# A change to a kernel

A Trainium2 kernel in raw Bass. Each change is traced through the code before it is run; then its result is given, and at the end why.

## The inputs

From the reference program:

~~~python
D_MODEL = 1024
BATCH = 1
SEQ = 512
DEPTH = 2
DEC_BATCH = 8
DEC_SEQ = 1
PAST_LEN = 4096
PAGE_SIZE = 128
N_MIXERS = 2
N_S5 = (DEPTH + 1) // 2
N_HG = DEPTH // 2
S5_GROUP = 16
S5_GROUPS = D_MODEL // S5_GROUP
S5_STATE = 64
S5_DT_MIN = 0.001
S5_DT_MAX = 0.1
HG_DK = 128
HG_HEADS = D_MODEL // HG_DK
HG_DV = D_MODEL // HG_HEADS
HG_WIDTH = HG_HEADS * HG_DK
HG_CHUNK = 64
N_MEM = 256
MEM_HEADS = 4
MEM_HD = D_MODEL // MEM_HEADS
FFN_DIM = 2816
EPS = 1e-6
kernel_name = "hybrid_s5_hgrn2_macaron_memxattn_step"
~~~

The reference program's inputs, by name, type and shape:

~~~text
x_prompt: float32 [1, 512, 1024]
x_sample: float32 [8, 1, 1024]
mem_prompt: float32 [1, 256, 1024]
state_s5_re: float32 [1, 8, 64, 64]
state_s5_im: float32 [1, 8, 64, 64]
state_hgrn: float32 [1, 8, 8, 128, 128]
cache_mem_k: float32 [2, 8, 256, 4, 256]
cache_mem_v: float32 [2, 8, 256, 4, 256]
ffn1_norm: float32 [2, 1024]
ffn1_w_in: float32 [2, 1024, 5632]
ffn1_w_out: float32 [2, 2816, 1024]
mix_norm: float32 [2, 1024]
xattn_norm: float32 [2, 1024]
mem_norm: float32 [2, 1024]
xattn_w_q: float32 [2, 1024, 1024]
xattn_w_kv: float32 [2, 1024, 2048]
xattn_w_o: float32 [2, 1024, 1024]
ffn2_norm: float32 [2, 1024]
ffn2_w_in: float32 [2, 1024, 5632]
ffn2_w_out: float32 [2, 2816, 1024]
s5_a_re: float32 [1, 64, 64]
s5_a_im: float32 [1, 64, 64]
s5_log_dt: float32 [1, 64]
s5_b_re: float32 [1, 64, 64, 16]
s5_b_im: float32 [1, 64, 64, 16]
s5_c_re: float32 [1, 64, 16, 64]
s5_c_im: float32 [1, 64, 16, 64]
s5_d: float32 [1, 64, 16]
s5_w_glu: float32 [1, 1024, 2048]
hg_w_in: float32 [1, 1024, 4096]
hg_lb_logits: float32 [2, 1024]
hg_norm: float32 [1, 128]
hg_w_out: float32 [1, 1024, 1024]
final_norm: float32 [1024]
~~~

## The kernel

This version passes the check below. Parts that the changes do not touch are left out, as marked.

~~~python
import math
import numpy as np
import concourse.bass as bass
from concourse import mybir
F32 = mybir.dt.float32
F32R = mybir.dt.float32r
I32 = mybir.dt.int32
ALU = mybir.AluOpType
ACT = mybir.ActivationFunctionType
AX = mybir.AxisListType
P = 128
D = 1024
KD = D // P
SEQ = 512
NS = 8
NT = SEQ + NS
HT = NT // 2
TF = SEQ // 2
TR = NT - TF
DEPTH = 2
FFN = 2816
FH = FFN // P // 2
# ... lines 23 to 37 left out
class Chain:
    def __init__(self, eng, sem):
        self.eng, self.sem, self.n, self.off = eng, sem, 0, 0
# ... lines 41 to 47 left out
    def done(self, turns):
# ... lines 49 to 53 left out
class Groups:
    def __init__(self, groups, filled, emptied, banks=4):
        self.groups, self.filled, self.emptied, self.banks = groups, filled, emptied, banks
    def before(self, q, engine):
        return sum(g[2] == engine for g in self.groups[:q])
# ... lines 59 to 71 left out
    def emptied_of(self, eng, what, a):
        q = self.at(what, a)
        eng.wait_ge(self.emptied[self.groups[q][2]], self.before(q + 1, self.groups[q][2]))
    def first(self, what):
        return next(q for q, g in enumerate(self.groups) if g[0] == what)
    def at(self, what, a):
        return next(q for q, g in enumerate(self.groups) if g[:2] == (what, a))
    def after(self, what):
        return 1 + max(q for q, g in enumerate(self.groups) if g[0] == what)
def streams():
    out = []
    for block, layer in BLOCKS:
        if block in ("ffn1", "ffn2"):
            for half in range(2):
                out += [(f"{block}_in{half}", layer, FH, KD), (f"{block}_out{half}", layer, 4, FH)]
        elif block == "s5":
            out += [("glu", layer, 8, KD)]
        elif block == "hgrn":
            out += [("hg_in", layer, 2 * HH, KD), ("hg_out", layer, 4, KD)]
# ... lines 91 to 93 left out
LAST = {"ffn1": "ffn1_out1", "ffn2": "ffn2_out1", "s5": "glu", "hgrn": "hg_out", "xattn": "xo"}
FIRST = {"ffn1": "ffn1_in0", "ffn2": "ffn2_in0", "hgrn": "hg_in", "xattn": "xq"}
def trunk_kernel(nc, i_, o_):
    ST = streams()
    first_pair, at_pair = {}, 0
    for name, layer, pairs, _ in ST:
# ... lines 100 to 104 left out
    norm_of = {(FIRST[b], l): r for r, (b, l) in enumerate(BLOCKS) if b in FIRST}
    norm_after = {(LAST[b], l): r + 1 for r, (b, l) in enumerate(BLOCKS)}
    split_norms = [r for r, (b, l) in enumerate(BLOCKS) if b in FIRST]
    gain_after = {k: r for k, r in norm_after.items() if r in split_norms}
    def at(name, shape, dtype, offset):
        return nc.alloc_sbuf_tensor_at(name, shape, dtype, offset=offset)
# ... lines 111 to 115 left out
    FRONT, REAR = TF * 4, 1152
    o_ah = off; off += 2 * KD * (FRONT + REAR)
    o_al = o_ah + KD * (FRONT + REAR)
    o_eps = off - (REAR - TR * 4)
    o_hid = off
    off += 2 * FH * (FRONT + REAR)
    CH = FH * P * 4
# ... lines 123 to 130 left out
    assert off <= nc.sbuf_usable_end, (off, nc.sbuf_usable_end)
    assert o_ah % 256 == 0 and o_hid % 256 == 0 and o_wh % 256 == 64 and o_wl % 256 == 64
    def split_tokens(name, kt, offset):
        step = kt * FRONT
        front = [at(f"{name}_front_{e}", [P, kt, TF], F32R, offset + e * step) for e in range(2)]
        offset += 2 * step
        rear = [at(f"{name}_rear_{e}", [P, kt, REAR // 4], F32R, offset + e * kt * REAR)[:, :, 0:TR] for e in range(2)]
        return tuple((front[e], rear[e]) for e in range(2))
    xT = at("xT", [P, KD, NT], F32, o_x)
    a_hi, a_lo = split_tokens("a", KD, o_ah)
    raw = at("raw", [P, 2, FH, P], F32, o_raw)
    w_hi = at("w_hi", [P, 2, FH, P], F32R, o_wh)
    w_lo8 = at("w_lo8", [P, 2, KD, P], F32R, o_wl)
    FREE_LOW = 2 * KD - FH
    w_lo11 = [at(f"w_lo11_{j}", [P, FH, P], F32R, o_wl + j * (2 * KD - FH) * P * 4) for j in range(2)]
    f_hi, f_lo = split_tokens("f", FH, o_hid)
# ... lines 147 to 152 stand in the diff
    eps = at("eps", [P, 2], F32, o_eps)
    spare = eps[:, 1:2]
    vec = at("vec", [P, NVEC], F32, o_const + 1024)
# ... lines 156 to 163 left out
    assert s == o_zeros
    kT = [at(f"kT{l}", [P, KD, NM], F32, o_kv + l * 16384) for l in range(DEPTH)]
    vM = [at(f"vM{l}", [P, 2, D], F32, o_kv + l * 16384 + 8192) for l in range(DEPTH)]
    xin = at("xin", [P, 4, D], F32, o_hid)
    xsin = at("xsin", [NS, D], F32, o_hid + 16384)
    vrows = at("vrows", [P, P], F32, o_hid + 28672)
    x_sum = at("x_sum", [P, 8], F32, o_hid + 29184)
    x_dev = at("x_dev", [P, 8], F32, o_hid + 29216)
    x_inv = at("x_inv", [P, 8], F32, o_hid + 29248)
    x_sq = [at(f"x_sq{u}", [P, D], F32, offset) for u, offset in enumerate(
        (o_tmp + 3 * TILE, o_tmp + 5 * TILE, o_tmp + TILE, o_hid + 20480, o_hid + 24576))]
    mT = at("mT", [P, KD, NM], F32, o_kv)
    min_ = at("min_", [P, 2, D], F32, o_kv + 8192)
# ... lines 177 to 190 left out
           for l in range(DEPTH)]
    kst = [[at(f"kst{l}{e}", [P, 2, P], F32, (o_wh + e * CH + rest, o_kv + 10240 + 1024 * e)[l]) for e in range(2)]
           for l in range(DEPTH)]
# ... lines 194 to 200 stand in the diff
           for q in range(7)] for l in range(DEPTH)]
    K_SLOT = [v if v < 12 else v - 4 for v in range(2 * NS)]
# ... lines 203 to 212 stand in the diff
    nmx = at("nmx", [P, 8, 2], F32, c); c += 64
# ... lines 214 to 220 stand in the diff
    hgK = [at(f"hgK{e}", [P, NT], F32, c + e * TILE) for e in range(2)]; c += 2 * TILE
    hgV = [at(f"hgV{e}", [P, NT], F32, c + e * TILE) for e in range(2)]; c += 2 * TILE
    hgG = [at(f"hgG{e}", [P, NT], F32, c + e * TILE) for e in range(2)]; c += 2 * TILE
# ... lines 224 to 233 left out
    assert c <= o_kv + 12288
    hS = at("hS", [P, NHC, P], F32, o_kv + 12288)
    lvl = [at(f"lvl{u}", [P, SEQ], F32, o_hid + KD * HTILE + 2048 * u) for u in range(len(LEVELS))]
    assert KD * HTILE + 2048 * len(LEVELS) <= FH * HTILE
    hO = at("hO", [P, KD, HTILE // 4], F32, o_hid + FH * HTILE)[:, :, 0:NT]
    c = o_hid + (FH + KD) * HTILE
# ... lines 240 to 242 left out
    assert c <= o_hid + 2 * FH * HTILE
# ... lines 244 to 249 left out
    assert c <= o_zeros + 512
    sX = at("sX", [UC, SG // 2, CS, SC], F32, o_hid)
    sY = at("sY", [YC, 4, CS, P], F32, o_hid)
    sFH = at("sFH", [P, 2, NJ, 1 + UC], F32, o_hid + 16384)
# ... lines 254 to 270 left out
    assert c <= o_s0 + 33408
# ... lines 272 to 283 left out
    assert c <= o_al
    rotR = at("rotR", [P, NJ // 2, 1 + UC], F32, o_ah)
    rotC = [at(f"rotC{h}", [P, NJ // 2, NC], F32, (o_al + 12288, o_hid + 37120)[h]) for h in range(2)]
    rotS = [at(f"rotS{h}", [P, NJ // 2, NC], F32, (o_tmp + 5 * TILE, o_hid + 41216)[h]) for h in range(2)]
# ... lines 288 to 294 left out
    u32 = at("u32", [P, KD, NT], F32, o_al)
# ... lines 296 to 303 left out
    yout = at("yout", [P, 4, D], F32, o_hid)
    ysout = at("ysout", [NS, D], F32, o_hid + 16384)
    lin = nc.alloc_psum_tensor("lin", [P, 2, 2, 512], F32)
    mis = nc.alloc_psum_tensor("mis", [P, 4, 512], F32)
    def lflat(j):
        return lin[:, j].rearrange("p a n -> p (a n)")[:, 512 - TF:512 + TR]
    def lpart(j, half):
        return lin[:, j, 1, 0:TR] if half else lin[:, j, 0, 512 - TF:512]
    COLS = (slice(0, TF), slice(TF, NT))
    def low_weights(n, j):
        return w_lo11[j][:] if ST[n][3] == FH else w_lo8[:, j]
# ... lines 315 to 318 left out
    def sem(name):
        return nc.alloc_semaphore(name)
# ... lines 321 to 330 left out
    squares_done = sem("squares_done")
    sums_done = sem("sums_done")
    root_done = sem("root_done")
# ... lines 334 to 339 stand in the diff
    s5_rows, s5_bin, s5_cin, s5_small = sem("s5_rows"), sem("s5_bin"), sem("s5_cin"), sem("s5_small")
    s5_sin, s5_phase, s5_square, s5_inverse = sem("s5_sin"), sem("s5_phase"), sem("s5_square"), sem("s5_inverse")
    s5_packed, row_scale = sem("s5_packed"), sem("row_scale")
# ... lines 343 to 354 left out
    for l in range(DEPTH):
        xa.append(dict(fill=sem(f"xa_fill{l}"), void={"dve": sem(f"xa_void_dve{l}"), "act": sem(f"xa_void_act{l}")},
                       max=sem(f"xa_max{l}"), prob=sem(f"xa_prob{l}"), pv=sem(f"xa_pv{l}"), o_hi=sem(f"xa_o_hi{l}")))
# ... lines 358 to 381 left out
    def weights(n, i, j):
        name, layer, _, kt = ST[n]
        if name[:3] == "ffn" and name[4:7] == "_in":
            half = int(name[7])
            w, c = i_[f"ffn{name[3]}_w_in"][layer], (i + half * FH) * P + j * FFN
        elif name[:3] == "ffn":
            half = int(name[8])
            w = i_[f"ffn{name[3]}_w_out"][layer][half * FH * P:(half + 1) * FH * P, :]
            c = (2 * i + j) * P
        elif name == "glu":
            return i * P, i_["s5_w_glu"][0].rearrange("(k p) (a n) -> p k a n", p=P, a=2)[:, :, 1 - j, :]
        elif name == "hg_in":
            w, c = i_["hg_w_in"][0], i // 2 * P + (2 + j if i % 2 else 1 - j) * D
        elif name == "hg_out":
# ... lines 396 to 403 left out
    def over_pairs(eng, n, body, hook=None):
        name, layer, pairs, _ = ST[n]
# ... lines 406 to 416 left out
    def chunk_after(n, j, last):
        if j == 0 or not last:
            return n
        return n + 1 if n + 1 < len(ST) and ST[n + 1][0] != "glu" else None
    def late_low(n, j, last):
        after = chunk_after(n, j, last)
        return after is not None and (ST[n][3] == FH or ST[after][3] == FH)
    LOW_PARTS = [n + 1 for n in range(len(ST) - 1) if ST[n][3] == FH and ST[n + 1][0] != "glu"]
    def hg_chunk(h, ahead):
        return number("hg_in", 1) if 2 * h + ahead < 2 * HH else number("hg_out", 1)
    def from_hidden(name):
        return FH if name[:3] == "ffn" and "_out" in name else KD if name in ("glu", "xo", "hg_out") else 0
    def hidden_before(n):
        return sum(from_hidden(s_[0]) for s_ in ST[:n])
    def number(name, layer=0):
        return next(n for n, s_ in enumerate(ST) if s_[:2] == (name, layer))
    def gate_base(n):
        per = {"ffn1_in0": FH, "ffn1_in1": FH, "ffn2_in0": FH, "ffn2_in1": FH, "hg_in": 2 * HH}
        return sum(per.get(s_[0], 0) for s_ in ST[:n])
# ... lines 436 to 448 left out
    KV_STEP = {("ffn1_in0", 1, i): i - 1 for i in range(1, FH)}
    KV_STEP.update({("ffn1_in1", 1, i): FH - 1 + i for i in range(KV - FH + 1)})
    LB_DIFF, LB_EXP, LB = (("ffn1_in1", 1, i) for i in (7, 8, 9))
    KV_OPEN, KV_CLOSE = ("ffn1_in0", 1, 0), ("ffn1_in1", 1, KV - FH + 1)
# ... lines 453 to 477 left out
    def rows_of(bank):
        return bank[:, 0:2 * P].rearrange("p (d h c) -> p h d c", d=2, h=MH)[:, :, :, 0:NS]
    XA_SCALE = 1.0 / math.sqrt(D // MH)
    made = []
    for h in range(HH + 2):
# ... lines 483 to 493 left out
        if 0 <= g < HH:
            made += [("D", (g, 0), "dve"), ("D", (g, 1), "dve"), ("B", (g, 0), "dve"), ("B", (g, 1), "dve")]
# ... lines 496 to 521 left out
    made += [("FU", q, "dve" if q % 2 else "act") for q in range(8)] + [("h0", 0, "dve")]
# ... lines 523 to 531 left out
        if u == 6:
            made += [("hs1", 0, "dve")]
    made += [("y", (7, e), "act") for e in range(2)]
# ... lines 535 to 540 stand in the diff
        if q + 1 == S5G.after("FU"):
            S5_ORDER += [("kv", c) for c in KV_AFTER[None]]
        if what == "Y" and a[1] == 1:
# ... lines 544 to 560 left out
    s5_norm = next((r for r, (b, l) in enumerate(BLOCKS) if b == "s5"), None)
    def times(eng, link, out_r, out_i, ar_, ai_, br_, bi_, tmp):
        link(eng.tensor_tensor(out_r, ar_, br_, ALU.mult))
        link(eng.tensor_tensor(tmp, ai_, bi_, ALU.mult))
        link(eng.tensor_tensor(out_r, out_r, tmp, ALU.subtract))
# ... lines 566 to 574 left out
    def table_part(eng, link, out, n, m, signs, j0, j1, tmp):
# ... lines 576 to 579 left out
        for e, sign in enumerate(signs):
# ... lines 581 to 584 left out
    with block:
        @block.sync
        def _(sp):
# ... lines 588 to 590 left out
            def keys(layer, f, b):
                v = NS * f + b
                sp.dma_start(kc[K_SLOT[v]][:], i_["cache_mem_k"][layer, b].rearrange("(t p) h d -> p t (h d)", p=P)
                             [:, :, f * (D // 2):(f + 1) * (D // 2)]).then_inc(keys_in[K_SLOT[v]], 16)
# ... lines 595 to 606 left out
            def caches(layer):
# ... lines 608 to 613 left out
                for b in range(4, NS):
                    G.emptied_of(sp, "B", (b - 4, 1))
                    keys(layer, 1, b)
                for b, last in ((5, 5), (6, 7)):
                    G.emptied_of(sp, "B", (last, 1))
# ... lines 619 to 621 left out
            def s5_parameters():
                sp.dma_start(min_[:], i_["mem_prompt"][0].rearrange("(t p) d -> p t d", p=P)).then_inc(mem_loaded, 16)
                for q, name in enumerate(("s5_a_re", "s5_a_im")):
# ... lines 625 to 646 left out
            def kv_load(l, c):
# ... lines 648 to 650 left out
                elif l == 0:
                    sp.wait_ge(lo_ready, 2 * first_pair["glu", 0] - 1 + c)
# ... lines 653 to 662 left out
            def s5_loads():
                sp.wait_ge(chunk_done, 2 * first_pair["ffn1_out1", 0])
                for part, name in enumerate(("state_s5_re", "state_s5_im")):
                    rows = i_[name][0].rearrange("b (j g) p -> (b j) (g p)", g=2)
                    for e in range(2):
                        sp.dma_start(hrow[:, part, e, :], rows[e * P:(e + 1) * P, :]).then_inc(s5_state_in, 16)
# ... lines 669 to 822 left out
        def _(pool):
# ... lines 824 to 844 left out
            def kv_low(l):
                for c in range(KV):
                    e, v = c % 2, KV * l + c
                    wait(pool, kv_lo, v)
                    if l == 0 and c == 0:
                        pool.wait_ge(chunk_done, 2 * first_pair["glu", 0])
                    pool.wait_ge(kv_hi, v + 1)
                    pool.tensor_tensor(kv_los[l][:, e, 0:KD, :], kv_raws[l][:, e, 0:KD, :],
                                       kv_his[l][:, e, 0:KD, :].bitcast(F32), ALU.subtract).then_inc(kv_lo, 1)
# ... lines 854 to 1086 left out
        def _(act):
            step = Chain(act, act_step)
            def split(p, j, n):
# ... lines 1090 to 1094 left out
                act.activation(w_hi[:, j, 0:kt, :], raw[:, j, 0:kt, :], ACT.Copy).then_inc(hi_ready, 1)
            def first_root():
# ... lines 1097 to 1110 left out
                act.activation(rstd[:, SEQ:NT], mis[:, 1, 0:NS], ACT.Copy).then_inc(root_done, 1)
            def root(r):
# ... lines 1113 to 1116 left out
                act.activation(two(t1[:]), mis[:, 0:2, 0:HT], ACT.Sqrt, bias=eps[:, 0:1],
                               scale=1.0 / D).then_inc(root_done, 1)
# ... lines 1119 to 1152 left out
            def kv_split(l, c):
# ... lines 1154 to 1157 left out
                else:
                    act.wait_ge(chunk_done, 2 * first_pair["ffn2_in0", 0] if l else 2 * first_pair["glu", 0] - 1 + c)
                act.activation(kv_his[l][:, e, 0:KD, :], kv_raws[l][:, e, 0:KD, :], ACT.Copy).then_inc(kv_hi, 1)
            def kv_evacuate(l, c):
# ... lines 1162 to 1168 left out
                act.activation(dst, kv_bank(c)[:, 0:NM], ACT.Copy).then_inc(kv_ev, 1)
            def kv_tokens(l, c):
# ... lines 1171 to 1173 left out
                if c < KD:
# ... lines 1175 to 1177 left out
                    act.activation(kst[l][e][:], src, ACT.Copy).then_inc(kv_ev2, 1)
# ... lines 1179 to 1183 left out
                act.activation(vM[l][:, :, m * P:(m + 1) * P], src, ACT.Copy).then_inc(kv_ev2, 1)
# ... lines 1185 to 1197 left out
            def prepare(first, end):
                G = S5P
                for q, (what, a, owner) in list(enumerate(G.groups))[first:end]:
# ... lines 1201 to 1204 left out
                    if what == "ms":
                        act.activation(m_sq[:], bank[:, 0:NM], ACT.Sqrt, bias=eps[:, 0:1], scale=1.0 / D)\
# ... lines 1207 to 1209 left out
                    elif what == "F":
                        act.activation(sTF[a // 8][:, a // 2 % 4, :, 2 * (a % 2):2 * (a % 2) + 2, :],
                                       bank.rearrange("p (j e n) -> p e j n", j=2, e=2), ACT.Copy)\
                            .then_inc(s5p_void["act"], 1)
                    else:
                        wait(act, s5_k_out, 16 * CS * a)
                        act.activation(sKst[:], bank[0:2 * SC, :].rearrange("p (j n) -> p j n", j=4), ACT.Copy)\
                            .then_inc(s5p_void["act"], 1)
            def memory(*at_):
                if at_ in MEM_SPLIT:
                    l, m0 = MEM_SPLIT[at_]
                    act.wait_ge(mem_normed, 2)
                    for m in range(m0, m0 + KD // 4):
                        g = V_MEM + KD * l + m
                        act.activation(mg_hi[l][:, m, :], mT[:, m, :], ACT.Copy, scale=vec[:, g:g + 1]).then_inc(mem_hi, 1)
# ... lines 1225 to 1240 left out
            def attend(layer, part):
                G, X = XAG[layer], xa[layer]
                for q in part:
                    what, a, owner = G.groups[q]
                    bank = xa_bank(q)
                    if what == "O":
                        h, e = a
# ... lines 1248 to 1257 stand in the diff
                    if what == "S":
                        h, e = a
                        act.wait_ge(X["max"], 2 * h + e + 1)
# ... lines 1261 to 1267 left out
                    elif what == "P":
# ... lines 1269 to 1272 left out
                        act.activation(pT[:, h % 2, :, 256 * e:256 * e + 256],
                                       bank.rearrange("p (m t) -> p m t", m=2), ACT.Copy).then_inc(X["void"]["act"], 1)
                    elif what == "W":
                        act.wait_ge(X["fill"], q + 1)
                        act.wait_ge(X["zeros"], layer + 1)
                        act.activation(pZ[:].rearrange("p t h b c -> p t h (b c)")[:, :, :, ::NS + 1],
                                       bank[:, 0:2 * NS * MH].rearrange("p (t b h) -> p t h b", t=2, h=MH), ACT.Copy)\
# ... lines 1280 to 1288 left out
            def s5():
                G, p0 = S5G, first_pair["ffn1_out1", 0]
                act.wait_ge(s5_rot, 1)
                for f in range(7):
# ... lines 1293 to 1295 left out
                    act.activation(z[:, :, 0:NC], xT[:, f, 0:SEQ].rearrange("p (n s) -> p s n", s=CS), ACT.Copy, scale=gain)
                    act.activation(z[:, 0, NC:YC], xT[:, f, SEQ:NT], ACT.Copy, scale=gain)
                    act.activation(z[:, CS - 1, YC:UC], xT[:, f, SEQ:NT], ACT.Copy, scale=gain).then_inc(s5_packed, 1)
                act.activation(spare, eps[:, 0:1], ACT.Sqrt)
                kv_split(0, 0)
                kv_split(0, 1)
                act.wait_ge(sums_done, s5_norm + 1)
                act.activation(rowN[:], mis[0:UC, 2, 0:CS * NC:NC], ACT.Sqrt, bias=eps[0:UC, 0:1], scale=1.0 / D)\
# ... lines 1304 to 1313 stand in the diff
                        if q == KV - 2:
                            act.wait_ge(kv_mm, KV - 1)
                            split(first_pair["glu", 0], 0, number("glu"))
# ... lines 1317 to 1322 left out
                    if what == "X":
# ... lines 1324 to 1326 left out
                        for u in range(4):
                            ins = act.activation(dst[:, u], src[:, u], ACT.Copy, scale=scale[:, u:u + 1])
# ... lines 1329 to 1339 left out
                    elif what == "y":
                        f, e = a
                        if e == 0:
                            act.activation(u32[:, f, SEQ:NT], bank[:, NC:YC], ACT.Gelu_apprx_tanh)
                        act.activation(u32[:, f, 0:SEQ].rearrange("p (n s) -> p n s", s=CS)[:, :, 4 * e:4 * e + 4],
# ... lines 1345 to 1351 stand in the diff
                        act.activation(spare, eps[:, 0:1], ACT.Gelu_apprx_tanh)
            def hg_in():
                G, x, p0 = HG, hidden_before(number("hg_out", 1)), first_pair["hg_in", 1]
                POOLS = 2 + len(LEVELS)
                for h in range(HH + 3):
# ... lines 1357 to 1361 left out
                    if 0 <= e < HH:
                        q = G.at("S", e)
                        act.wait_ge(hg["fill"], q + 1)
                        act.activation(sRow[:].rearrange("p a b -> p (a b)"), hg_bank(q)[:, 0:2 * P], ACT.Copy)\
                            .then_inc(hg["void_act"], 1)
                    if 0 <= g < HH:
                        for what, dst in (("V", vTok), ("K", kTok)):
                            q = G.at(what, g)
                            act.wait_ge(hg["fill"], q + 1)
                            act.activation(dst[:].rearrange("p a b -> p (a b)"), hg_bank(q), ACT.Copy)\
                                .then_inc(hg["void_act"], 1)
                    if h < HH:
# ... lines 1374 to 1380 left out
                        if h >= 2:
                            G.emptied_of(act, "B", (h - 2, 1))
# ... lines 1383 to 1386 left out
                    if 0 <= d < HH:
                        if d == HH - 1:
                            G.emptied_of(act, "R", (d, 0))
                            act.activation(h_hi[:, d, 0:TF], hO[:, d, 0:TF], ACT.Copy).then_inc(hg["front"], 1)
                        G.emptied_of(act, "R", (d, 1))
                        cols = slice(TF if d == HH - 1 else 0, NT)
                        act.activation(h_hi[:, d, cols], hO[:, d, cols], ACT.Copy).then_inc(h_hi_done, 1)
                    if 0 <= e < HH:
                        G.emptied_of(act, "T", e)
                        G.emptied_of(act, "O", (e, 1))
# ... lines 1397 to 1399 left out
                    if h < HH:
# ... lines 1401 to 1403 left out
                        act.activation(hgK[b][:], hgK[b][:], ACT.Copy, scale=lbv[:, 5, h:h + 1])
# ... lines 1405 to 1418 left out
                    if h < HH:
# ... lines 1420 to 1422 left out
                        if h >= 2:
                            G.emptied_of(act, "D", (h - 2, 1))
# ... lines 1425 to 1434 left out
                    if 0 <= g < HH:
                        act.wait_ge(rows_in[g % 2], 16 * (1 + g // 2 + 1))
                        for s_ in range(NS):
                            ins = act.activation(sS[g % 2][:, s_], sS[g % 2][:, s_], ACT.Copy, scale=fS[g % 2][:, s_:s_ + 1])
# ... lines 1439 to 1455 left out
            def stream(n):
                name, layer, pairs, kt = ST[n]
                r, after, g0 = norm_of.get((name, layer)), gain_after.get((name, layer)), gate_base(n)
                def body(p, i, first, last):
                    for j in range(2):
# ... lines 1461 to 1470 left out
                        elif is_in(name):
# ... lines 1472 to 1474 left out
                            ins.then_inc(h_hi_done, 1)
# ... lines 1476 to 1510 left out
            def last_gained(half):
                cols = COLS[half]
                act.wait_ge(used[1], ALL_PAIRS + half)
                act.activation(t2[:, cols], xT[:, KD - 1, cols], ACT.Square).then_inc(y_gained, 1)
# ... lines 1515 to 1529 left out
            act.activation(t1[:, 0:2], mis[:, 0, 0:2], ACT.Sqrt, bias=eps[:, 0:1], scale=1.0 / D).then_inc(root_done, 1)
# ... lines 1531 to 1536 left out
            act.activation(t1[0:NS, 4:5], mis[0:NS, 0, 4:5], ACT.Sqrt, bias=eps[0:NS, 0:1],
                           scale=1.0 / D).then_inc(root_done, 1)
# ... lines 1539 to 1542 left out
        def _(dve):
            step = Chain(dve, dve_step)
            def split(p, j, n):
# ... lines 1546 to 1549 left out
                dve.tensor_tensor(low_weights(n, j), raw[:, j, 0:kt, :], w_hi[:, j, 0:kt, :].bitcast(F32),
                                  ALU.subtract).then_inc(lo_ready, 1)
# ... lines 1552 to 1575 left out
            def first_lo(half, m):
                return dve.scalar_tensor_tensor(out=a_lo[half][:, m, :], in0=xT[:, m, COLS[half]],
                                                scalar=vec[:, NORM_ROW[0] + m:NORM_ROW[0] + m + 1],
                                                in1=a_hi[half][:, m, :].bitcast(F32), op0=ALU.mult, op1=ALU.subtract)
# ... lines 1580 to 1590 left out
            for m in range(FRONT_TILES):
                dve.tensor_scalar(a_hi[0][:, m, :], xT[:, m, 0:TF], vec[:, NORM_ROW[0] + m:NORM_ROW[0] + m + 1], None,
# ... lines 1593 to 1608 left out
            def attend(layer, part):
                G, X, link = XAG[layer], xa[layer], step.link
                if part[0] == XA_MAIN:
# ... lines 1612 to 1625 left out
                for q in part:
                    what, a, owner = G.groups[q]
                    bank = xa_bank(q)
                    for u in WEIGHTED.get((what, a), []):
                        weighted(u)
                    if what == "B":
# ... lines 1632 to 1635 left out
                        for t in range(2):
                            for g in range(2):
                                c = 4 * b + 2 * f + g
                                k_ = kc[K_SLOT[v]][:, t, g * NM:(g + 1) * NM]
# ... lines 1640 to 1658 left out
                    if owner != "dve":
                        continue
                    dve.wait_ge(X["fill"], q + 1)
# ... lines 1662 to 1673 stand in the diff
                for q, (what, a, owner) in list(enumerate(G.groups))[first:end]:
                    bank = mis[:, q % 4, :]
                    if owner != "dve":
# ... lines 1677 to 1702 left out
            def memory(*at_):
                if MEM_NORM.get(at_) == 0:
# ... lines 1705 to 1711 left out
                if at_ in MEM_SPLIT:
                    l, m0 = MEM_SPLIT[at_]
                    dve.wait_ge(mem_normed, 2)
                    for m in range(m0, m0 + KD // 4):
                        g = V_MEM + KD * l + m
                        dve.wait_ge(mem_hi, KD * l + m + 1)
                        dve.scalar_tensor_tensor(out=mg_lo[l][:, m, :], in0=mT[:, m, :], scalar=vec[:, g:g + 1],
                                                 in1=mg_hi[l][:, m, :].bitcast(F32), op0=ALU.mult,
                                                 op1=ALU.subtract).then_inc(mem_lo, 1)
            def s5():
# ... lines 1722 to 1724 left out
                dve.wait_ge(used[1], first_pair["glu", 0])
# ... lines 1726 to 1739 left out
                for q, (what, a, owner) in enumerate(G.groups):
# ... lines 1741 to 1748 left out
                    if (what, a) == ("Y", (7, 1)):
                        split(first_pair["glu", 0], 0, number("glu"))
# ... lines 1751 to 1759 left out
                    if what == "h0":
# ... lines 1761 to 1770 left out
                    elif what == "Y":
                        dst, src = y_out_of(a, bank)
                    dve.tensor_copy(dst, src).then_inc(s5_void["dve"], 1)
# ... lines 1774 to 1784 stand in the diff
                if half == 0:
                    G.all_emptied(dve, G.at("h0", 0) + 1)
                    link(dve.memset(sFH[:, :, :, 0], 0.0))
# ... lines 1788 to 1790 left out
                def turn(f, back):
# ... lines 1792 to 1797 left out
                    dve.tensor_tensor(x[:, 0], a[:, 0], b[:, 1], ALU.subtract if back else ALU.add)
                    link(dve.tensor_tensor(x[:, 1], a[:, 1], b[:, 0], ALU.add if back else ALU.subtract))
# ... lines 1800 to 1812 left out
            def sample_states():
# ... lines 1814 to 1816 left out
                for e in range(2):
                    link(dve.tensor_tensor(hs1[:, e], hs0[:, e], lam(0), ALU.mult))
                    link(dve.tensor_tensor(hst[:, e], hs0[:, 1 - e], lam(1), ALU.mult))
                    link(dve.tensor_tensor(hs1[:, e], hs1[:, e], hst[:, e], ALU.add if e else ALU.subtract))
# ... lines 1821 to 1823 left out
            def lower_bound_difference():
                l0, l1 = vec[:, V_LB:V_LB + HH], vec[:, V_LB + HH:V_LB + 2 * HH]
                step.link(dve.tensor_tensor(lbv[:, 4], l0, l1, ALU.max))
                step.link(dve.tensor_tensor(lbv[:, 0], l0, lbv[:, 4], ALU.subtract))
                dve.tensor_tensor(lbv[:, 1], l1, lbv[:, 4], ALU.subtract).then_inc(hg["lb_diff"], 1)
# ... lines 1829 to 1836 left out
            def hg_in():
                G, link, x, p0 = HG, step.link, hidden_before(number("hg_out", 1)), first_pair["hg_in", 1]
                g0, POOLS = gate_base(number("hg_in", 1)), 2 + len(LEVELS)
# ... lines 1840 to 1864 left out
                def states(g):
                    dve.wait_ge(hg["fill"], G.at("D", (g, 1)) + 1)
                    for n in range(NHC):
                        add = hg_bank(G.at("D", (g, n % 2)))[:, (n // 2) * P:(n // 2 + 1) * P]
# ... lines 1869 to 1878 left out
                def hidden_lo(d):
                    dve.wait_ge(h_hi_done, x + d + 1)
                    cols = slice(TF if d == HH - 1 else 0, NT)
                    dve.tensor_tensor(h_lo[:, d, cols], hO[:, d, cols], h_hi[:, d, cols].bitcast(F32), ALU.subtract)\
                        .then_inc(h_lo_done, 1)
                for h in range(HH + 3):
# ... lines 1885 to 1887 left out
                    if 0 <= d < HH:
                        for half in range(2):
                            q, cols = G.at("R", (d, half)), slice(half * HT, (half + 1) * HT)
# ... lines 1891 to 1941 left out
                    if h < HH:
                        for u, level in enumerate(LEVELS):
# ... lines 1944 to 1946 left out
                            dve.tensor_tensor(w[:, :, 0], edge, c[:, :, 0], ALU.subtract).then_inc(hg["decay"], 1)
# ... lines 1948 to 2000 left out
            def stream(n):
                name, layer, pairs, kt = ST[n]
                r, after, g0 = norm_of.get((name, layer)), gain_after.get((name, layer)), gate_base(n)
                h0 = hidden_before(n)
                def hidden_lo(i):
                    dve.wait_ge(h_hi_done, h0 + i + 1)
                    for out, high, cols in zip(f_lo, f_hi, COLS):
                        ins = dve.tensor_tensor(tile(out, i), t3[:, cols], tile(high, i).bitcast(F32), ALU.subtract)
                    ins.then_inc(h_lo_done, 1)
# ... lines 2010 to 2083 left out
            def last_tile(half):
                cols = COLS[half]
# ... lines 2086 to 2090 left out
                dve.tensor_tensor(acc[:, cols], acc[:, cols], t2[:, cols], ALU.add).then_inc(y_scale, 1)
# ... lines 2092 to 2111 left out
        def _(pe):
# ... lines 2113 to 2154 left out
            def kv_turn(l, c):
                v = KV * l + c
                pe.wait_ge(kv_ev, v + 1)
                for t in range(2):
                    cols = slice(t * P, (t + 1) * P)
# ... lines 2160 to 2297 left out
            def s5():
# ... lines 2299 to 2309 left out
                for kind, q in S5_ORDER:
# ... lines 2311 to 2316 left out
                    if q in (2, 4):
                        pe.wait_ge(used[q // 2 - 1], first_pair["glu", 0])
# ... lines 2319 to 2494 left out
            def hg_in(chunk):
                p0, x0 = first_pair["hg_in", 1], hidden_before(number("hg_out", 1))
                def projected(items):
                    p = first_pair["hg_out", 1]
                    for j, k in items:
# ... lines 2500 to 2502 left out
                        for half in range(2):
                            if k == KD - 1 and half == 0:
                                pe.wait_ge(hg["front"], 2)
                            else:
                                pe.wait_ge(h_lo_done, x0 + k + 1)
                            for u, (w, x) in enumerate(((w_hi, h_hi), (w_hi, h_lo), (w_lo8, h_hi))):
                                ins = pe.matmul(lpart(j, half), w[:, j, k, :], x[:, k, COLS[half]],
# ... lines 2510 to 2558 left out
                projected([(1, 5), (0, 6), (0, 7), (1, 6), (1, 7)])
                HG.all_emptied(pe, len(HG.groups))
            def stream(n):
                name, layer, pairs, kt = ST[n]
# ... lines 2563 to 2569 stand in the diff
                    x_done, x0 = h_lo_done, hidden_before(n)
                else:
                    r_in = next(norm_of[k_] for k_ in reversed([s_[:2] for s_ in ST[:n + 1]]) if k_ in norm_of)
                    x_done, x0 = a_lo_done, KD * split_norms.index(r_in)
                def first_chunks(j):
                    def product(j, w, x, half, start=False, stop=False):
                        for k in range(kt):
                            if x is x_hi and j == 0 and w is w_hi:
# ... lines 2578 to 2581 left out
                            if x is x_lo and j == 0:
# ... lines 2583 to 2590 left out
                    if j == 0:
                        pe.wait_ge(hi_ready, 1)
                        product(0, w_hi, x_hi, 0, start=True)
                        pe.wait_ge(lo_ready, 1)
                        product(0, w_lo8, x_hi, 0)
                        product(0, w_hi, x_hi, 1, start=True)
                        product(0, w_hi, x_lo, 0, stop=True)
                        product(0, w_lo8, x_hi, 1)
                        pe.wait_ge(hi_ready, 2)
                        pe.wait_ge(in_evac["dve"], 5)
                        for half in range(2):
                            product(1, w_hi, x_hi, half, start=True)
                        product(0, w_hi, x_lo, 1, stop=True).then_inc(chunk_done, 1)
                        return
                    for half in range(2):
                        product(1, w_hi, x_lo, half)
                    first_sums()
                    pe.wait_ge(lo_ready, 2)
                    for half in range(2):
                        ins = product(1, w_lo8, x_hi, half, stop=True)
                    ins.then_inc(chunk_done, 1)
                def chunk(p, j, first, low_last=False):
# ... lines 2613 to 2615 left out
                    def high_weights(half, u, ks, start):
                        for k in ks:
                            pe.matmul(lpart(j, half), high[:, k, :], (x_lo if u else x_hi)[half][:, k, :],
                                      start=start and u == 0 and k == 0, stop=False)
                    def low_weight_tiles(half, ks):
                        for k in ks:
                            ins = pe.matmul(lpart(j, half), low[:, k, :], x_hi[half][:, k, :], start=False, stop=k == kt - 1)
                        return ins
                    if first:
                        early = FREE_LOW if n in LOW_PARTS else kt - 2
# ... lines 2626 to 2632 stand in the diff
                            if len(ks) > 1:
                                if n in LOW_PARTS:
                                    pe.wait_ge(lo_part, LOW_PARTS.index(n) + 1)
# ... lines 2636 to 2650 left out
                    elif kt == FH:
# ... lines 2652 to 2667 left out
                def last_chunk(p):
# ... lines 2669 to 2671 left out
                    for half in range(2):
                        for u, x in enumerate((x_hi, x_lo)):
# ... lines 2674 to 2679 left out
                        for k in range(kt):
                            ins = pe.matmul(lpart(1, half), low[:, k, :], x_hi[half][:, k, :], start=False, stop=k == kt - 1)
                        ins.then_inc(chunk_done, 1)
                def body(p, i, first, last):
                    if name == "hg_out" and first:
                        return
                    for j in range(2):
# ... lines 2687 to 2693 left out
                        if name == "glu" and first and j == 0:
# ... lines 2695 to 2701 left out
            def rows_out(t, tiles):
                cols = P if t < 4 else NS
                for m in tiles:
                    pe.wait_ge(y_gained, m + 1 if m < KD - 1 else Y_FRONT if t < 2 else Y_REAR)
                    ins = pe.transpose(y_bank(t, m // 4)[0:cols, m % 4 * P:(m % 4 + 1) * P],
                                       yG[:, m, t * P:t * P + cols], ident[:])
                    if m % 4 == 3:
                        ins.then_inc(y_tr, 1)
            def token_sums(tiles):
                for t in tiles:
                    cols = slice(t * P, min((t + 1) * P, NT))
                    ins = pe.matmul(mis[0:cols.stop - cols.start, 0, t:t + 1], acc[:, cols], ones[:, 0:1],
# ... lines 2714 to 2762 left out
~~~

## The check

Each version is built for the chip and then run in the instruction-level simulator with its race detector on. The run must end, and the outputs must be finite and agree with the reference within bounds. A version can fail by a data race, a semaphore race, a deadlock, NaN or inf, wrong values, a read of memory that it has not written, or a refusal by the build. The simulator fills memory that was never written with NaN and refuses most reads of bytes that still belong to an earlier tile.

## Change 1, to the kernel above

~~~diff
--- before.py
+++ after.py
@@ -147,6 +147,12 @@
     HTILE = FRONT + REAR
     h_hi = at("h_hi", [P, KD, HTILE // 4], F32R, o_hid)[:, :, 0:NT]
     h_lo = at("h_lo", [P, KD, HTILE // 4], F32R, o_hid + FH * HTILE)[:, :, 0:NT]
+    o_lo = o_hid + (FH * HTILE + 255) // 256 * 256
+    assert o_lo + KD * HTILE <= o_hid + 2 * FH * HTILE
+    g_hi, g_lo = ((at(f"g_front_{e}", [P, KD, TF], F32R, o),
+                   at(f"g_rear_{e}", [P, KD, REAR // 4], F32R, o + KD * FRONT)[:, :, 0:TR]) for e, o in enumerate((o_hid, o_lo)))
+    g_pair = [[at(f"g_pair_{e}_{k}", [P, 2, (KD * FRONT + k * (REAR - FRONT)) // 4], F32R, o + k * FRONT)[:, :, 0:TF]
+               for k in range(KD)] for e, o in enumerate((o_hid, o_lo))]
     ident = at("ident", [P, P], F32, o_const)
     ones = at("ones", [P, P], F32, o_const + 512)
     zeros = at("zeros", [P, P], F32, o_zeros)
@@ -194,7 +200,10 @@
     qT = at("qT", [P, KD, NT], F32, o_s0)
     pP = [at(f"pP{e}", [P, 2, 2, NM], F32, (o_tmp + 5 * TILE, o_ah + 16384)[e]) for e in range(2)]
     pT = at("pT", [P, 2, 2, SEQ], F32, o_ah + 24576)
-    kc = [at(f"kc{q}", [P, 2, D // 2], F32, o_hid + 2 * HTILE + 4096 * (q // 2) + (FH * HTILE if q % 2 else 0)) for q in range(8)]
+    o_key = KD * FRONT + 2 * REAR
+    kc = [at(f"kc{q}", [P, 2, D // 2], F32, (o_lo if q % 2 else o_hid) + (2 * FRONT if q < 2 else o_key + 4096 * (q // 2 - 1)))
+          for q in range(8)]
+    assert o_hid + o_key + 3 * 4096 <= o_lo and o_lo + o_key + 3 * 4096 <= o_hid + 2 * FH * HTILE
     kc += [at(f"kc{8 + q}", [P, 2, D // 2], F32, o_ah + 4096 * q) for q in range(4)]
     vc = [[at(f"vc{l}{q}", [P, 2, D], F32, (o_s0 + 16640, o_s0 + 24832, o_tmp + TILE, o_ah, o_ah + 8192,
                                             o_kv + 16384 * (1 - l), o_kv + 16384 * (1 - l) + 8192)[q])
@@ -203,10 +212,10 @@
     assert K_SLOT[NS:] == [8, 9, 10, 11] * 2
     V_SLOT = [0, 1, 2, 5, 6, 3, 4, 0]
     oS = at("oS", [P, NM], F32, o_ah + 20480)
-    c = o_hid + 2 * HTILE + 4 * 4096
+    c = o_hid + 2 * FRONT + 4096
     pZ = at("pZ", [P, 2, MH, NS, NS], F32, c); c += 2048
-    assert c <= o_hid + FH * HTILE
-    c += FH * HTILE - 2048
+    assert c <= o_hid + KD * FRONT
+    c = o_lo + 2 * FRONT + 4096
     sT = at("sT", [P, 2, NS * MH], F32, c); c += 256
     pS = at("pS", [NS * MH, NM], F32, c); c += 1024
     mx = at("mx", [P, 8, 2], F32, c); c += 64
@@ -214,7 +223,7 @@
     den = at("den", [P, 8, 2], F32, c); c += 64
     rden = at("rden", [P, 8, 2], F32, c); c += 64
     ssm = at("ssm", [NS * MH, 4], F32, c); c += 32
-    assert c <= o_hid + 2 * FH * HTILE
+    assert c <= o_lo + KD * FRONT
     c = o_s0
     hgF = at("hgF", [P, NT], F32, c); c += TILE
     hgQ = [at(f"hgQ{e}", [P, NT], F32, c + e * TILE) for e in range(2)]; c += 2 * TILE
@@ -334,6 +343,7 @@
     gate_out = sem("gate_out")
     h_hi_done = sem("h_hi_done")
     h_lo_done = sem("h_lo_done")
+    front_lo_done = sem("front_lo_done")
     dve_step, act_step, pool_step = sem("dve_step"), sem("act_step"), sem("pool_step")
     f_out = sem("f_out")
     gated = sem("gated")
@@ -535,6 +545,8 @@
     S5_BANKS = [0, 1, 2, 3, 4, 5, 7, 6] + [q % 6 for q in range(len(made) - 8)]
     S5G = Groups(made, s5_fill, s5_void, banks=S5_BANKS)
     KV_AFTER = {None: [0, 1, 2], 0: [3, 4], 1: [5, 6], 2: [7, 8], 3: [9, 10], 4: [11, 12], 5: [13], 6: [14], 7: []}
+    HIDDEN = [(0, 0, 6, 1), (0, 6, 7, 1), (1, 0, 3, 1), (0, 7, 8, 1), (1, 3, 6, 2), (1, 6, 8, 2)]
+    assert sum(part[3] for part in HIDDEN) == KD
     S5_ORDER = []
     for q, (what, a, _) in enumerate(made):
         S5_ORDER.append(("group", q))
@@ -1248,10 +1260,10 @@
                         act.wait_ge(X["fill"], q + 1)
                         if h:
                             G.emptied_of(act, "B", (NS - 1, 0))
-                        act.activation(h_hi[:, 2 * h + e, 0:SEQ], bank, ACT.Copy).then_inc(X["o_hi"], 1)
+                        act.activation(g_pair[0][2 * h + e], bank.rearrange("p (a n) -> p a n", a=2), ACT.Copy).then_inc(X["o_hi"], 1)
                     if what == "V":
                         act.wait_ge(X["fill"], q + 1)
-                        act.activation(h_hi[:, 0:KD, SEQ:NT].rearrange("p (h d) b -> p h d b", d=2), rows_of(bank),
+                        act.activation(g_hi[1][:, :, SEQ - TF:TR].rearrange("p (h d) b -> p h d b", d=2), rows_of(bank),
                                        ACT.Copy).then_inc(h_hi_done, KD)
                     if owner != "act":
                         continue
@@ -1304,10 +1316,11 @@
                     .then_inc(root_done, 1)
                 act.wait_ge(s5_rot_out, 16 * 4)
                 act.wait_ge(row_scale, 1)
-                def hidden(tiles):
-                    for k in tiles:
-                        G.emptied_of(act, "y", (k, 1))
-                        act.activation(h_hi[:, k, :], u32[:, k, :], ACT.Copy).then_inc(h_hi_done, 1)
+                def hidden(parts):
+                    for half, first, end, inc in parts:
+                        G.emptied_of(act, "y", (end - 1, 1))
+                        act.activation(g_hi[half][:, first:end, :], u32[:, first:end, COLS[half]], ACT.Copy)\
+                            .then_inc(h_hi_done, inc)
                 for kind, q in S5_ORDER:
                     if kind == "kv":
                         kv_step(0, q)
@@ -1345,7 +1358,7 @@
                                        bank[:, 0:4 * YC].rearrange("p (t n) -> p n t", t=4)[:, 0:NC, :],
                                        ACT.Gelu_apprx_tanh).then_inc(s5_void["act"], 1)
                         if e:
-                            hidden({5: range(3), 6: range(3, 5), 7: range(5, KD)}.get(f, ()))
+                            hidden({5: HIDDEN[0:1], 6: HIDDEN[1:3], 7: HIDDEN[3:]}.get(f, ()))
                         continue
                     act.activation(dst, src, ACT.Copy).then_inc(s5_void["act"], 1)
                     if (what, a) == ("FU", 15):
@@ -1662,12 +1675,12 @@
                     if what == "O":
                         h, e = a
                         dve.wait_ge(X["o_hi"], 2 * h + e + 1)
-                        dve.tensor_tensor(h_lo[:, 2 * h + e, 0:SEQ], bank, h_hi[:, 2 * h + e, 0:SEQ].bitcast(F32),
-                                          ALU.subtract)\
+                        dve.tensor_tensor(g_pair[1][2 * h + e], bank.rearrange("p (a n) -> p a n", a=2),
+                                          g_pair[0][2 * h + e].bitcast(F32), ALU.subtract)\
                             .then_inc(h_lo_done if a == (MH - 1, 1) else X["void"]["dve"], 1)
                     elif what == "V":
                         dve.wait_ge(h_hi_done, hidden_before(number("xo", layer)) + KD)
-                        hi, lo = (t[:, 0:KD, SEQ:NT].rearrange("p (h d) b -> p h d b", d=2) for t in (h_hi, h_lo))
+                        hi, lo = (t[1][:, :, SEQ - TF:TR].rearrange("p (h d) b -> p h d b", d=2) for t in (g_hi, g_lo))
                         dve.tensor_tensor(lo, rows_of(bank), hi.bitcast(F32), ALU.subtract).then_inc(h_lo_done, KD - 1)
             def prepare(first, end):
                 G = S5P
@@ -1774,11 +1787,13 @@
                     if what == "hfin" or what == "hs1":
                         dve.wait_ge(s5_void["dve"], G.before(q + 1, "dve"))
                         dve.nop().then_inc(s5_fin, 1)
-                h0 = hidden_before(number("glu"))
-                for k in range(KD):
-                    dve.wait_ge(h_hi_done, h0 + k + 1)
-                    dve.tensor_tensor(h_lo[:, k, :], u32[:, k, :], h_hi[:, k, :].bitcast(F32), ALU.subtract)\
-                        .then_inc(h_lo_done, 1)
+                done = hidden_before(number("glu"))
+                for half, first, end, inc in HIDDEN:
+                    done += inc
+                    dve.wait_ge(h_hi_done, done)
+                    dve.tensor_tensor(g_lo[half][:, first:end, :], u32[:, first:end, COLS[half]],
+                                      g_hi[half][:, first:end, :].bitcast(F32), ALU.subtract)\
+                        .then_inc(h_lo_done if half else front_lo_done, end - first)
             def scan(half):
                 G, link = S5G, step.link
                 nj = NJ // 2
@@ -2563,7 +2578,7 @@
                 r = norm_of.get((name, layer))
                 hidden = from_hidden(name)
                 if hidden and kt == KD:
-                    x_hi, x_lo = (tuple(t[:, :, cols] for cols in COLS) for t in (h_hi, h_lo))
+                    x_hi, x_lo = (tuple(t[:, :, cols] for cols in COLS) for t in (h_hi, h_lo)) if name == "hg_out" else (g_hi, g_lo)
                 else:
                     x_hi, x_lo = (f_hi, f_lo) if hidden else (a_hi, a_lo)
                 if hidden:
@@ -2626,7 +2641,9 @@
                         for ks in (range(kt - 2), range(kt - 2, kt - 1), range(kt - 1, kt)):
                             for half in range(2):
                                 for k in ks:
-                                    if half == 0:
+                                    if name == "glu" and half == 0:
+                                        pe.wait_ge(front_lo_done, k + 1)
+                                    elif name == "glu" or half == 0:
                                         pe.wait_ge(x_done, x0 + k + 1)
                                     for u in range(2):
                                         high_weights(half, u, (k,), True)
~~~

### Trace

1. The diff, in order.
 - Layout: `o_lo`, split tensors `g_hi` and `g_lo`, and views `g_pair`, all in `o_hid`.
 - Keys: `kc0..7` move around the new tiles.
 - `pZ` moves to `o_hid + 2*FRONT + 4096`. `sT`, `pS`, `mx`, `nmx`, `den`, `rden` and `ssm` move to the same offset from `o_lo`. The asserts change.
 - A new semaphore `front_lo_done`, and a list `HIDDEN`.
 - ScalarE attention: O writes `g_pair[0]`, V writes the `g_hi[1]` tail.
 - ScalarE s5: `hidden` runs by halves.
 - VectorE attention and s5: the low parts go to `g_pair[1]` and `g_lo`.
 - TensorE: glu and xo read `g_hi`/`g_lo`. glu waits on `front_lo_done` for half 0 and `h_lo_done` for half 1.

2. Sizes. FRONT = 1024, REAR = 1152, HTILE = 2176, FH = 11. FH*HTILE = 23936, rounded up to 24064 = 94*256. The low tiles end at 24064 + 17408 = 41472, below 47872. The front takes 0..8192 and the rear 8192..17408. Both asserts hold.

3. Does `g_pair` address the split tiles? The row step is 8192 + 128k bytes. With base 1024k, the second row begins at 8192 + 1152k, which is rear tile k. For k = 0 the rows are 0 and 8192; for k = 3 they are 3072 and 11648; for k = 7 they are 7168 and 16256. Each row is cut to 256 elements. Tokens 256..511 are the first 256 columns of the rear, and V fills columns `SEQ - TF:TR` = 256:264. `bank.rearrange("p (a n) -> p a n", a=2)` gives [128,2,256], the same shape. The second dimension steps along a partition inside the declared row, so the operand is legal. ScalarE and VectorE may read PSUM and write SBUF.

4. Key slots. `o_key` = 8192 + 2304 = 10496. Slot 0 covers 2048..6144, slot 2 10496..14592, slot 4 14592..18688, slot 6 18688..22784. The odd slots repeat this from `o_lo`, ending at 46848. Head 0 writes tiles 0 and 1: fronts 0..2048, rears 8192..10496. It touches no key slot. Heads 1 to 3 write above that, and ScalarE has `if h: G.emptied_of(act, "B", (NS - 1, 0))` ahead of them. VectorE waits on `o_hi` before each O low write. The key overlap keeps the existing order.

5. s5 staging. `sY` has four blocks of 4*1024 = 4096 bytes from `o_hid`. Are any overwritten early?
 - After y(5,1), part (0,0,6,1) writes 0..6144, inside the first two blocks.
 - After y(6,1), parts (0,6,7,1) and (1,0,3,1) write 6144..7168 and 8192..11648, below 12288.
 - Part (1,0,3) waits only for y(2,1), but the part ahead of it on the same queue has waited for y(6,1).
 - The last three parts follow the wait for y(7,1).

 The removed code reached 6528 and 10880 at the same two points. The new limits stay within the same block boundaries.

6. Counts for glu. `h_hi_done` rises by 1,1,1,1,2,2, reaching 1,2,3,4,6,8, and VectorE waits for exactly those values above its base. `front_lo_done` rises by 6, 1, 1 to 8. `h_lo_done` rises by 3, 3, 2 to 8, so later `hidden_before` bases stay right. TensorE waits for k+1 on each semaphore. Tile 0 front needs 1 and gets 6; tile 5 rear needs 6 and gets it from part (1,3,6); tile 7 needs 8. No printed producer in this list depends on glu's products, so no cycle appears.

7. Selection of operands. `hg_out` keeps the whole-row `h_hi` and `h_lo`, which `hg_in` still writes. glu and xo get the `g` tuples, whose writers are all changed. High parts are covered because VectorE waits for `h_hi_done` or `o_hi` before the low part TensorE waits for.

8. `pZ`. It has 2*4*8*8*4 = 2048 bytes, now at 6144..8192. Before, it lay at 4352 + 16384 = 20736..22784, while `h_hi` ended at 17408, so O never touched it. Now `g_pair[0][6]` writes its front row to 6144..7168 and `g_pair[0][7]` to 7168..8192. These are all of `pZ`: t = 0 under tile 6, t = 1 under tile 7. W fills `pZ` through ScalarE, and it is the widened probability operand for the V products.

9. Is V finished with `pZ` before O(3,0) is evacuated? The only added condition on an O write is emptied B(7,0), a key-score group. It says nothing about V. The O write waits for `X["fill"]` at its own q+1, so it would cover V's reads of `pZ` only if TensorE issued them ahead of that increment.

10. The group list is left out, but the counts hint at its order. VectorE's V adds `KD - 1` = 7 to `h_lo_done`, and O(3,1) adds 1. xo's TensorE waits x0+1 for tile 0, whose rear includes the V columns, so V has to precede O(3,1). Seven released tiles at V means tiles 0..6 are claimed complete, so O(3,0), tile 6, precedes V on VectorE. The order fitting both is O(3,0), V, O(3,1). `fill` counts groups in that order, so ScalarE may write tile 6 as soon as O(3,0) is filled; if TensorE issued V's products only after that, they could still read `pZ` at t = 0. None of the printed lines makes that ScalarE write wait for V. The Trainium skill's overview page states that engines run independently and meet only at semaphores, so the overlap would be unordered. A separate bank wait could permit another list order, so this remains an inference.

11. The neighbours from `o_lo` + 6144. The sum 256 + 1024 + 64*4 + 32 = 1568 ends at 7712, under low tiles 6 and 7. The prompt statistics must be used before O of head 3 can be produced. `sT` and `pS` feed the sample probabilities before V. These are less exposed than `pZ`.

12. Clearing `pZ`. `X["zeros"]` announces it, but the clear and its waits are left out. The target now overlaps glu's front tiles 6 and 7, which it formerly did not. Whether its wait covers glu's last read is not shown.

13. Weighing. The split layout, glu counts and key slots close. The move of `pZ` under head 3's output does not: the changed ScalarE O write has no printed wait for V, and the increments suggest O(3,0) comes first. The forecast is a data race on `pZ` between that write and TensorE's V reads, with the hidden group order as the main doubt.

Verdict before the run: it fails with a data race (chance of passing: 42 in 100).

### Result

The version read memory that it had not written, or went out of bounds.

~~~text
RuntimeError: Attempt to read data for sbuf tensor g_front_0_65 (id: 22) accessed memory that's potentially conflicting with
  - g_pair_0_0_69 (line 110, 
~~~

## Trying a fix

The message, cut after "(line 110,", refuses a read through `g_front_0_65` because its bytes belong to `g_pair_0_0_69`, the view for e = 0, k = 0. That view starts at `o_hid`, and its first row is the 1024 bytes of `g_hi[0]` tile 0; its second row starts at 8192, in `g_rear_0`. The changed O branch of ScalarE writes tile 0 through `g_pair[0][0]`, whereas xo's `x_hi` is `g_hi`. Addresses agree, but ownership follows the tensor name. VectorE repeats the slip with `g_pair[1]` and `g_lo`. A repair must write each byte through the tensor that reads it: two writes per O group, front and rear, on both engines, with the increment on the second. Changing the readers instead would break glu, which shares them.

~~~diff
--- before.py
+++ after.py
@@ -152,6 +152,4 @@
     g_hi, g_lo = ((at(f"g_front_{e}", [P, KD, TF], F32R, o),
                    at(f"g_rear_{e}", [P, KD, REAR // 4], F32R, o + KD * FRONT)[:, :, 0:TR]) for e, o in enumerate((o_hid, o_lo)))
-    g_pair = [[at(f"g_pair_{e}_{k}", [P, 2, (KD * FRONT + k * (REAR - FRONT)) // 4], F32R, o + k * FRONT)[:, :, 0:TF]
-               for k in range(KD)] for e, o in enumerate((o_hid, o_lo))]
     ident = at("ident", [P, P], F32, o_const)
     ones = at("ones", [P, P], F32, o_const + 512)
@@ -1261,5 +1259,6 @@
                         if h:
                             G.emptied_of(act, "B", (NS - 1, 0))
-                        act.activation(g_pair[0][2 * h + e], bank.rearrange("p (a n) -> p a n", a=2), ACT.Copy).then_inc(X["o_hi"], 1)
+                        act.activation(g_hi[0][:, 2 * h + e, :], bank[:, 0:TF], ACT.Copy)
+                        act.activation(g_hi[1][:, 2 * h + e, 0:SEQ - TF], bank[:, TF:SEQ], ACT.Copy).then_inc(X["o_hi"], 1)
                     if what == "V":
                         act.wait_ge(X["fill"], q + 1)
@@ -1676,6 +1675,8 @@
                         h, e = a
                         dve.wait_ge(X["o_hi"], 2 * h + e + 1)
-                        dve.tensor_tensor(g_pair[1][2 * h + e], bank.rearrange("p (a n) -> p a n", a=2),
-                                          g_pair[0][2 * h + e].bitcast(F32), ALU.subtract)\
+                        dve.tensor_tensor(g_lo[0][:, 2 * h + e, :], bank[:, 0:TF],
+                                          g_hi[0][:, 2 * h + e, :].bitcast(F32), ALU.subtract)
+                        dve.tensor_tensor(g_lo[1][:, 2 * h + e, 0:SEQ - TF], bank[:, TF:SEQ],
+                                          g_hi[1][:, 2 * h + e, 0:SEQ - TF].bitcast(F32), ALU.subtract)\
                             .then_inc(h_lo_done if a == (MH - 1, 1) else X["void"]["dve"], 1)
                     elif what == "V":
~~~

Every attention byte is now written and read through `g_hi` or `g_lo`. The two writes cover tokens 0..255 and 256..511, and V still fills columns 256..263. Counts stay equal, since only the second instruction increments and each queue is in order, as in the printed `f_lo` loop. The main risk is the overlap of `pZ` with tiles 6 and 7, whose order against V rests on left-out lines. The message named tile 0, not `pZ`, which favours a pass moderately. Chance of passing: 69 in 100.

The patched version passed the check.

The run confirms that `pZ` raised no report in its place; the patched version was not run on a chip. The patch only quiets the check, with the same bytes and waits. It gives up the one-instruction write through `g_pair`. No run tested the VectorE hunk alone. "Changing the readers instead would break glu" is false: the operand line already selects by `name`. The "must" for two writes is too strong: views of one allocation would also do.

## Why change 1 failed

The rule comes from the stated check: most reads under one tensor are refused while the bytes still belong to another. Before the change, the O write and xo's operands both used slices of `h_hi` and `h_lo`, one allocation each, so no second name arose. By the code's own arithmetic, this read on a chip would get the bytes just written. Only the checker objects; no chip run is shown.

The trace in hindsight. Step 3 proved the addresses of `g_pair` and closed there, without asking under which tensor name the bytes were written. Step 7 then said that the `g` tuples have "writers ... all changed", which is true of the addresses only. The separate `at(...)` calls, set beside the stated check, would have shown the fault.

Step 13 also counted the split layout as closed, and that is where the version failed. Steps 10 and 13 forecast a race on `pZ` instead. The patched version keeps that placement and the same waits ahead of the O writes, and its run reported no race. The order inferred in step 10, with V's reads left open behind O(3,0), was taken from increments of 7 and 1 and should not have carried the verdict. That run settles nothing about a chip. The sums in steps 2, 5 and 11 recount correctly.

To carry over. When a change gives a second allocated tensor to bytes that another tensor covers, check for each read that the last writer used the same tensor and not merely the same address; views of one allocation pass where, after a write through one overlapping allocation, most reads through another are refused.
